# A change to a kernel

A Trainium2 kernel in raw Bass. Each change is traced through the code before it is run; then its result is given, and at the end why.

## The inputs

From the reference program:

~~~python
D_MODEL = 1024
BATCH = 1
SEQ = 1024
DEPTH = 1
DEC_BATCH = 1
DEC_SEQ = 256
PAST_LEN = 128
ATTN_WIDTH = D_MODEL // 2
RWKV_WIDTH = D_MODEL - ATTN_WIDTH
ATTN_HEADS = 4
ATTN_QK_DIM = ATTN_WIDTH // (2 * ATTN_HEADS)
ATTN_V_DIM = 2 * ATTN_QK_DIM
RWKV_HEAD = 64
RWKV_HEADS = RWKV_WIDTH // RWKV_HEAD
DECAY_LORA = 32
AAA_LORA = 32
GATE_LORA = 96
ATTN_COLS = 3 * ATTN_WIDTH
RWKV_COLS = 3 * RWKV_WIDTH + 2 * DECAY_LORA + 2 * AAA_LORA + GATE_LORA
IN_COLS = ATTN_COLS + RWKV_COLS
RWKV_SPLITS = tuple(int(s) for s in np.cumsum([RWKV_WIDTH] * 3 + [DECAY_LORA] * 2 + [AAA_LORA] * 2 + [GATE_LORA])[:-1])
N_EXPERTS = 16
EXPERT_FF = 2 * D_MODEL
CAPACITY_FACTOR = 2
Q_BLOCK = 128
NORM_EPS = 1e-6
GN_EPS = 64e-5
kernel_name = 'hybrid_diffattn_rwkv7_ec_encoder'
_drawn_inputs = setup_inputs
def setup_inputs(seed: int = 0) -> dict:
    key = jax.random.key(seed)
    ks = jax.random.split(key, 32)
    nrm = lambda i, shape, s: jax.random.normal(ks[i], shape, jnp.float32) * s
    L = DEPTH
    return {
        'x_prompt': nrm(0, (BATCH, SEQ, D_MODEL), 1.0),
        'x_sample': nrm(1, (DEC_BATCH, DEC_SEQ, D_MODEL), 1.0),
        'norm1_g': 1.0 + nrm(2, (L, D_MODEL), 0.02),
        'w_in': nrm(3, (L, D_MODEL, IN_COLS), D_MODEL ** -0.5),
        'lambda_qk': nrm(4, (L, 4, ATTN_QK_DIM), 0.1),
        'subln_g': 1.0 + nrm(5, (L, ATTN_V_DIM), 0.02),
        'shift_mu': jax.random.uniform(ks[6], (L, 2, RWKV_COLS), jnp.float32, 0.0, 0.5),
        'w0': jax.random.uniform(ks[7], (L, 2, RWKV_WIDTH), jnp.float32, -6.0, -0.5),
        'w2': nrm(8, (L, 2, DECAY_LORA, RWKV_WIDTH), 0.1 * DECAY_LORA ** -0.5),
        'a0': nrm(9, (L, 2, RWKV_WIDTH), 0.1),
        'a2': nrm(10, (L, 2, AAA_LORA, RWKV_WIDTH), 0.1 * AAA_LORA ** -0.5),
        'g2': nrm(11, (L, GATE_LORA, RWKV_WIDTH), GATE_LORA ** -0.5),
        'k_k': 0.85 + nrm(12, (L, RWKV_WIDTH), 0.02),
        'k_a': 1.0 + nrm(13, (L, RWKV_WIDTH), 0.02),
        'r_k': nrm(14, (L, RWKV_HEADS, RWKV_HEAD), 0.1),
        'lnx_w': 1.0 + nrm(15, (L, RWKV_WIDTH), 0.02),
        'lnx_b': nrm(16, (L, RWKV_WIDTH), 0.02),
        'w_out': nrm(17, (L, D_MODEL, D_MODEL), D_MODEL ** -0.5),
        'norm2_g': 1.0 + nrm(18, (L, D_MODEL), 0.02),
        'w_router': nrm(19, (L, D_MODEL, N_EXPERTS), D_MODEL ** -0.5),
        'w_gate': nrm(20, (L, N_EXPERTS, D_MODEL, EXPERT_FF), D_MODEL ** -0.5),
        'w_up': nrm(21, (L, N_EXPERTS, D_MODEL, EXPERT_FF), D_MODEL ** -0.5),
        'w_down': nrm(22, (L, N_EXPERTS, EXPERT_FF, D_MODEL), EXPERT_FF ** -0.5),
        'final_g': 1.0 + nrm(23, (D_MODEL,), 0.02),
    }
def setup_inputs(seed=0):
    import zlib
    import numpy as np
    out = dict(_drawn_inputs(seed))
    spreads = {}
    factors = {'lambda_qk': 5.417,
     'subln_g': 3.793,
     'w2': 8.0,
     'a0': 3.12,
     'a2': 3.612,
     'k_k': 5.205,
     'k_a': 4.886,
     'lnx_w': 4.621,
     'lnx_b': 7.245,
     'norm2_g': 4.31,
     'final_g': 2.903}
    for name, (base, spread) in spreads.items():
        noise = np.random.default_rng([zlib.crc32(name.encode()), seed]).standard_normal(out[name].shape)
        drawn = base * np.exp(spread * noise) if base else spread * noise
        out[name] = __import__('jax').numpy.asarray(drawn.astype(out[name].dtype))
    for name, factor in factors.items():
        out[name] = (out[name] * factor).astype(out[name].dtype)
    return out
~~~

## The kernel

This version passes the check below. Parts that the changes do not touch are left out, as marked.

~~~python
import math
from contextlib import ExitStack
import concourse.bass as bass
from concourse import mybir
import numpy as np
P = 128
D = 1024
KD = D // P
T0, T1 = 1024, 256
NT = T0 + T1
NTT = NT // P
HEADS_A = 4
AW = 512
RW = 512
RT = RW // P
# ... lines 16 to 19 left out
C = 64
NE = 16
FF = 2048
CAP0, CAP1 = 2 * T0 // NE, 2 * T1 // NE
SLOTS = CAP0 + CAP1
# ... lines 25 to 31 stand in the diff
P_MU = 0
P_W0 = P_MU + 2 * ZT
# ... lines 34 to 40 left out
BIAS_W = T0 + T0 - P
def build(nc, tokens, gains, sub_g, w_in, lam_qk, par, w2, a2, g2, w_out, w_router,
          w_gate, w_up, w_down, c_bias, c_mask, out):
# ... lines 44 to 52 left out
    with ExitStack() as ctx:
        def sb(name, shape, dt=F32):
            return ctx.enter_context(nc.sbuf_tensor(name, shape, dt))
# ... lines 56 to 63 stand in the diff
        small = sb("small", [P, 64])
        subg = sb("subg", [P, P])
        restart = sb("restart", [P, 2 * RT * C])
        g2s = sb("g2s", [GATE, RW])
        lamr = sb("lamr", [P, 384])
        arena = sb("arena", [P, 48140])
        def at(off, *dims):
            n = int(np.prod(dims))
            v = arena[:, off:off + n]
            if len(dims) == 1:
                return v
            if len(dims) == 2:
                return v.rearrange("p (a b) -> p a b", b=dims[1])
            if len(dims) == 3:
                return v.rearrange("p (a b c) -> p a b c", b=dims[1], c=dims[2])
            return v.rearrange("p (a b c d) -> p a b c d", b=dims[1], c=dims[2], d=dims[3])
        F16 = mybir.dt.float16
        W_SCALE = 256.0
        Q_SCALE = 0.125
        PRODUCTS = ((0, 0), (0, 1), (1, 0))
        A_, B_, C_, D_ = 0, 10240, 20480, 25600
        E_ = D_ + ZT * NT
# ... lines 86 to 101 left out
        ps = ctx.enter_context(nc.psum_tensor("ps", [P, 8 * 512], F32))
        carry = sb("carry", [P, 4])
        def bank(b, n=512):
            return ps[:, b * 512:b * 512 + n]
        sems = {}
        def sem(name):
            sems[name] = ctx.enter_context(nc.semaphore(name))
            return sems[name]
        consts_in = sem("consts_in")
        tables_in = sem("tables_in")
# ... lines 112 to 130 left out
        with nc.Block() as block:
            @block.sync
            def _(sp):
                sp.dma_start(ident[:, :], c_mask[:, 0:P]).then_inc(consts_in, 16)
# ... lines 135 to 146 left out
                sp.dma_start(onesbd[:, :], c_mask[:, P:2 * P]).then_inc(tables_in, 16)
# ... lines 148 to 155 stand in the diff
                        sp.wait_ge(w_in_split, 2 * j + b)
# ... lines 157 to 174 left out
            def _(act):
                act.wait_ge(eps_ready, 1)
                def pair(j):
                    for b in range(2):
# ... lines 179 to 181 left out
                        act.activation(small[:, 2 + b:3 + b], small[:, b:b + 1], ACT.Sqrt,
                                       bias=cst[:, 0:1], scale=1.0 / D).then_inc(rms_ready, 1)
# ... lines 184 to 190 left out
                def keep_v(j):
                    for b in range(2):
                        act.wait_ge(v_psum, 2 * j + b + 1)
                        act.activation(vt[:, ds(2 * j + b, 1), :].rearrange("p a b -> p (a b)"),
                                       bank(4 + b), ACT.Copy, scale=1.0 / W_SCALE).then_inc(v_ready, 1)
                def weights_hi(n, b):
                    act.wait_ge(w_in_in[b], 16 * n + 16)
                    act.activation(wb2[:, b, 0], wraw[b], ACT.Copy, scale=W_SCALE).then_inc(w_in_hi, 1)
                pair(0)
                act.wait_ge(wv_in, 16)
                act.activation(wv2[:, 0], wv, ACT.Copy, scale=W_SCALE).then_inc(w_in_hi, 1)
# ... lines 202 to 207 left out
                with act.Fori(0, ZT // 2) as j:
                    for b in range(2):
# ... lines 210 to 214 left out
                        act.activation(zpad[:, b, 2 + T0:2 + NT], ps[:, b * 2048 + T0:b * 2048 + NT],
                                       ACT.Copy, scale=1.0 / W_SCALE).then_inc(proj_out, 1)
                def keep_qk(j, b, more):
# ... lines 218 to 220 left out
                    act.activation(qk[:, 2 * j + b, :], ps[:, b * 2048:b * 2048 + NT], ACT.Copy,
                                   scale=(Q_SCALE if 2 * j + b < HEADS_A else 1.0) / W_SCALE).then_inc(proj_out, 1)
# ... lines 223 to 226 left out
            def _(v):
                v.memset(cst[:, 0:1], NORM_EPS)
                v.memset(carry[:, :], 0.0)
                v.memset(cst[:, 1:2], GN_EPS).then_inc(eps_ready, 1)
# ... lines 231 to 371 left out
        with nc.Block() as block:
# ... lines 373 to 392 left out
            def _(pe):
                pe.wait_ge(tables_in, 5 * 16)
# ... lines 395 to 414 left out
            def _(act):
# ... lines 416 to 419 left out
                for n, (what, f, d, _) in enumerate(items):
# ... lines 421 to 428 left out
                    else:
# ... lines 430 to 434 left out
                        else:
                            first = P_W0 if what == "sig" else P_A0
                            act.activation(oba[:, a % 2], src, ACT.Sigmoid,
                                           bias=pars[:, first + RT * d + f:first + RT * d + f + 1])
# ... lines 439 to 441 left out
            def _(v):
                v.memset(loraw, 0.0).then_inc(loraw_zero, 1)
                v.wait_ge(tables_in, 5 * 16)
# ... lines 445 to 448 left out
                v.tensor_reduce(small[:, 16:18], lamr[:, 256:384].rearrange("p (a b) -> p a b", b=64),
                                AX, ALU.add).then_inc(lam_dot, 1)
# ... lines 451 to 486 left out
        bias = [at(E_ + 2 * KD * P, BIAS_W)] + [at(A_ + 4096 + h * BIAS_W, BIAS_W) for h in range(HEADS_A - 1)]
# ... lines 488 to 496 left out
        NR = 5
# ... lines 498 to 512 left out
        with nc.Block() as block:
# ... lines 514 to 568 left out
            def _(act):
                def probs(u):
                    n = units[u][2]
                    for m in range(2):
                        act.wait_ge(scores_read, 2 * u + m + 1)
                        act.activation(sc[:, u % 2, m, 0:n], sc[:, u % 2, m, 0:n], ACT.Exp,
                                       bias=srow[:, u % NR, m:m + 1],
# ... lines 576 to 598 left out
                act.activation(ostat[:, 1], ostat[:, 0], ACT.Sqrt, bias=cst[:, 0:1],
                               scale=1.0 / P).then_inc(act_small, 1)
                for g, (h, u, w) in enumerate(TAIL):
                    act.wait_ge(oT_psum, g + 1)
                    act.copy(qk[:, h, u * P:(u + w) * P], bank(g % 4, w * P)).then_inc(oT_read, 1)
            @block.vector
            def _(v):
# ... lines 606 to 621 left out
                def difference(u):
# ... lines 623 to 631 left out
                    v.scalar_tensor_tensor(pd[:, u % 2, 0:n], sc[:, u % 2, 1, 0:n], r[:, 5:6],
                                           sc[:, u % 2, 0, 0:n], ALU.mult, ALU.add).then_inc(pd_ready, 1)
# ... lines 634 to 648 left out
                                               ALU.mult, ALU.mult).then_inc(on_ready, 1)
        yacc = at(B_ + RT * NT, RT, NT)
# ... lines 651 to 657 stand in the diff
        ext = [at(o2 + d * 5 * W, 5, W) for d in range(2)]
        o2 += 10 * W
        ar = [[at(o2 + (2 * d + b) * 2 * W, NI, 2, C) for b in range(2)] for d in range(2)]
        o2 += 8 * W
        bt = [at(o2 + d * W, NI, C) for d in range(2)]
        o2 += 2 * W
        kt = [at(o2 + d * W, NI, C) for d in range(2)]
# ... lines 665 to 691 stand in the diff
        assert o1 <= B_
        state = [sb(f"state{d}", [P, RT, C]) for d in range(2)]
        eb = sb("eb", [P, 2, 2, NI])
# ... lines 695 to 698 left out
        cum_ready = [sem(f"cum_ready{d}") for d in range(2)]
# ... lines 700 to 706 stand in the diff
        tok_read = [sem(f"tok_read{d}") for d in range(2)]
        inv_ready = [sem(f"inv_ready{d}") for d in range(2)]
        ax_psum = [sem(f"ax_psum{d}") for d in range(2)]
        prod_ready = [sem(f"prod_ready{d}") for d in range(2)]
        xax_psum = [sem(f"xax_psum{d}") for d in range(2)]
        state_ready = [sem(f"state_ready{d}") for d in range(2)]
        invT_final = [sem(f"invT_final{d}") for d in range(2)]
        g_psum = [sem(f"g_psum{d}") for d in range(2)]
        u_psum = [sem(f"u_psum{d}") for d in range(2)]
# ... lines 716 to 718 left out
        NPR = NL + 4
        TOKENS = {2: ((0, 0), (1, 0)), 3: ((0, 1), (1, 1)), 4: ((0, 2), (1, 2))}
        assert NL == 5
# ... lines 722 to 727 left out
        def place(d, c):
# ... lines 729 to 741 stand in the diff
                for g in range(NG):
# ... lines 743 to 750 left out
                    for d in range(2):
# ... lines 752 to 754 left out
                        sp.dma_start(flat(vb[d]).rearrange("p (a b) -> p a b", b=2 * C),
                                     feat[F_V:F_V + RT, :, first:first + 2 * C].rearrange("t p n -> p t n")
# ... lines 757 to 773 stand in the diff
                def at_bank(d, b, i, w=C):
                    o = (4 * d + b) * 512 + i * w
                    return ps[:, o:o + w]
# ... lines 777 to 782 stand in the diff
                        ins = pe.matmul(out[h], lhsT[h], ident[h, h], start=True, stop=True)
                    return ins
                def step(g):
                    par = g % 2
                    for b, x in ((0, bt), (2, kt)):
                        for d in range(2):
# ... lines 789 to 792 left out
                            for i in range(NI):
                                ins = heads(at_bank(d, b + i // 4, i % 4, 2 * C), x[d][:, i],
# ... lines 795 to 815 stand in the diff
                            x = (vb, bt, kt)[q][dt]
                            for i in range(NI):
                                ins = turned(at_bank(dt, 3, i), x[:, i])
                            ins.then_inc(tok_psum[dt], 1)
# ... lines 820 to 831 stand in the diff
                            pe.wait_ge(state_ready[d], 2 * g + c + 1)
                            if c == 0:
                                pe.wait_ge(tok_read[d], NTOK * (g + 1))
                            for f in range(RT):
                                i = 2 * f + place(d, c)
                                heads(at_bank(d, 3, f), ar[d][par][:, i, 0], state[d][:, f], stop=False)
                                ins = heads(at_bank(d, 3, f), km[d][:, i, 0], tokv[d][:, i], start=False)
                            ins.then_inc(g_psum[d], 1)
                        for d in range(2):
# ... lines 841 to 846 stand in the diff
                        for d in range(2):
                            for f in range(RT):
                                i = 2 * f + place(d, c)
                                heads(at_bank(d, 1, f), state[d][:, f], ar[d][par][:, i, 1], stop=False)
# ... lines 851 to 857 stand in the diff
                for g in range(NG):
                    step(g)
            @block.scalar
            def _(act):
                def decays(g, d):
                    cum, exc = ext[d][:, 0], cin[d][:, 3]
                    act.wait_ge(cum_ready[d], g + 1)
                    for slot, src, sign in (((1, exc, 1), (2, cum, -1)) if d == 0 else ((1, exc, -1), (2, exc, 1))):
                        act.activation(ext[d][:, slot], src, ACT.Exp, scale=sign * DECAY)
                    act.activation(eb[:, g % 2, d, :].unsqueeze(2),
                                   cum.rearrange("p (a b) -> p a b", b=C)[:, :, C - 1:C],
                                   ACT.Exp, scale=DECAY)
                    act.drain()
# ... lines 871 to 883 stand in the diff
                                     bank(4 * dt + 3)).then_inc(tok_read[dt], 1)
                    for c in range(2):
                        for d in range(2):
                            act.wait_ge(g_psum[d], 2 * g + c + 1)
                            act.copy(flat(gu[d]), bank(4 * d + 3, RT * C)).then_inc(prod_ready[d], 1)
                        for d in range(2):
                            act.wait_ge(u_psum[d], 2 * g + c + 1)
                            act.copy(flat(gu[d]), bank(4 * d, RT * C)).then_inc(prod_ready[d], 1)
# ... lines 892 to 900 left out
            def _(v):
# ... lines 902 to 909 left out
                def rates(g, d, part):
# ... lines 911 to 915 left out
                    elif part == 1:
                        v.scalar_tensor_tensor(
                            t2.rearrange("p (a b) -> p a b", b=2 * C), ic_.rearrange("p (a b) -> p a b", b=2 * C), -1.0,
                            pars[:, P_KA:P_KA + RT].unsqueeze(2).broadcast_to([P, RT, 2 * C]), ALU.add, ALU.mult)
                    else:
                        v.scalar_tensor_tensor(t2, t2, 1.0, k_, ALU.add, ALU.mult)
                def blocks(g, d):
                    r_, kk_ = cin[d][:, 0], cin[d][:, 2]
                    ea, er = (ext[d][:, 1 - d], ext[d][:, d])
                    ebk, t1, t2 = (ext[d][:, q] for q in range(2, 5))
                    par = g % 2
                    v.wait_ge(exp_ready[d], g + 1)
                    v.scalar_tensor_tensor(ar[d][par][:, :, 0], items(kk_), -1.0, items(ea), ALU.mult, ALU.mult)
                    v.tensor_tensor(ar[d][par][:, :, 1], items(r_), items(er), ALU.mult)
                    if g:
                        v.wait_ge(tok_psum[d], NTOK * g)
                    v.tensor_tensor(flat(bt[d]), t1, ebk, ALU.mult)
# ... lines 933 to 969 stand in the diff
                        if more:
                            for d in range(2):
                                if c == 0:
                                    running(g + 1, d)
                                else:
                                    blocks(g + 1, d)
                        for d in range(2):
                            v.wait_ge(y_psum[d], 2 * g + c + 1)
                            v.tensor_copy(carry[0:1, 0:1], carry[0:1, 1:2])
                            v.tensor_tensor(flat(state[d][:, :, :]), flat(state[d][:, :, :]),
                                            bank(4 * d + 2, RT * C), ALU.add)
                            first = tokens_of(g, d) + place(d, c) * C
                            y = yacc[:, :, first:first + C]
                            v.tensor_tensor(y, y, bank(4 * d + 1, RT * C).rearrange("p (a b) -> p a b", b=C), ALU.add)
                            v.drain().then_inc(y_read[d], 1)
                            if c == 1 and (not more or STEPS[g + 1][2] == 0):
                                if more:
                                    v.memset(flat(state[d][:, :, :]), 0.0)
                            else:
                                gn, cn = (g, c) if d == 0 else (g + c, 1 - c)
                                e = eb[:, gn % 2, d, :].rearrange("p (a b) -> p a b", b=2)
                                e = e[:, :, place(d, cn):place(d, cn) + 1]
# ... lines 992 to 998 stand in the diff
                    running(0, d)
# ... lines 1000 to 1003 left out
                for d in range(2):
                    v.drain().then_inc(state_ready[d], 1)
                    blocks(0, d)
# ... lines 1007 to 1029 left out
        HALF = T0 // 2
        aff = at(o_aff, HALF)[0:NROW]
        flip = at(o_aff + HALF, P)
# ... lines 1033 to 1049 left out
        with nc.Block() as block:
            @block.sync
            def _(sp):
# ... lines 1053 to 1055 left out
                    sp.dma_start(wo_raw[:, RT * b:RT * b + RT], w_out[RT * b * P:(RT * b + RT) * P]
                                 .rearrange("(k p) n -> p k n", p=P)).then_inc(wo_in[b], 16)
# ... lines 1058 to 1064 stand in the diff
                pool.wait_ge(post_in, 32)
                for f in range(RT - 1):
# ... lines 1067 to 1104 left out
            def _(act):
# ... lines 1106 to 1108 left out
                def root(f):
# ... lines 1110 to 1112 left out
                    act.activation(rstd[:, f % 2].rearrange("p a b -> p (a b)"),
                                   bank(3 + 4 * (f % 2), 2 * NTT), ACT.Sqrt, bias=cst[:, 1:2],
                                   scale=1.0 / C).then_inc(std_ready, 1)
                def weights_hi(first, end):
                    act.wait_ge(wo_in[first // RT], 16)
                    for k in range(first, end):
                        if k >= 2:
                            act.wait_ge(wo_lo, k - 1)
                        act.activation(wo2[:, k, 0], wo_raw[:, k], ACT.Copy, scale=W_SCALE).then_inc(wo_hi, 1)
# ... lines 1122 to 1133 left out
            def _(v):
                def centre(f):
                    v.wait_ge(sum_psum, f + 1)
                    v.scalar_tensor_tensor(yacc[:, f], ps[:, 0:NT], -1.0 / C, yacc[:, f],
                                           ALU.mult, ALU.add).then_inc(centred, 1)
# ... lines 1139 to 1142 left out
                def normed(f):
# ... lines 1144 to 1150 left out
                    v.scalar_tensor_tensor(y, y, pars[:, P_LB + f:P_LB + f + 1], bonus[:, f],
                                           ALU.add, ALU.add).then_inc(normed_ready, 1)
# ... lines 1153 to 1183 left out
        rms6_ready = sem("rms6_ready")
        h6_ready = sem("h6_ready")
# ... lines 1186 to 1193 left out
        def weight_chunk(k, e):
            if k < 16:
                w, rows, cols = (w_gate, w_up)[k // 2 % 2], k % 2 * (D // 2), k // 4 * 512
# ... lines 1197 to 1200 left out
        with nc.Block() as block:
            @block.sync
            def _(sp):
                for k in range(AHEAD):
                    sp.dma_start(slot(k), weight_chunk(k, 0)).then_inc(w_in_ring[k], 16)
                def store(j, b):
# ... lines 1207 to 1209 left out
                    sp.wait_ge(h6_ready, 2 * j + b + 1)
# ... lines 1211 to 1231 left out
            def _(pe):
                pe.drain().then_inc(out_psum, 2)
                pe.wait_ge(tables_in, 8 * 16)
# ... lines 1235 to 1241 left out
                def turn(t, b):
                    pe.wait_ge(h6_ready, t + 1)
# ... lines 1244 to 1276 left out
            def _(act):
                act.drain().then_inc(logit_read, 1)
                def root(t, b):
# ... lines 1280 to 1282 left out
                    act.activation(small[:, 2 + b:3 + b], small[:, b:b + 1], ACT.Sqrt,
                                   bias=cst[:, 0:1], scale=1.0 / D).then_inc(rms6_ready, 1)
                def keep(t, b):
# ... lines 1286 to 1289 left out
                    act.copy(logit[:, ds(t, 1)].rearrange("p a b -> p (a b)"),
                             bank(6, NE)).then_inc(logit_read, 1)
# ... lines 1292 to 1306 left out
            def _(v):
# ... lines 1308 to 1314 left out
                v.wait_ge(tables_in, 8 * 16)
                with v.Fori(0, NTT // 2) as j:
                    for b in range(2):
                        v.wait_ge(out_psum, 2 * j + b + 3)
                        v.wait_ge(x6_in[b], 16 * j + 16)
                        v.scalar_tensor_tensor(x6[:, b], ps[:, b * 1024:(b + 1) * 1024], 1.0 / W_SCALE,
                                               x6[:, b], ALU.mult, ALU.add).then_inc(x2_ready, 1)
                        v.wait_ge(rms6_ready, 2 * j + b + 1)
# ... lines 1323 to 1325 left out
                        v.scalar_tensor_tensor(h6[:, b], x6[:, b], small[:, 4 + b:5 + b], g2n,
                                               ALU.mult, ALU.mult).then_inc(h6_ready, 1)
# ... lines 1328 to 1391 left out
        with nc.Block() as block:
# ... lines 1393 to 1406 left out
            def _(pool):
# ... lines 1408 to 1416 left out
                def add_rows(e):
# ... lines 1418 to 1420 left out
                    for g, (src, n) in enumerate(((ye, CAP0), (ys, CAP1))):
                        pool.indirect_dma_start(resid[:, :],
                                                bass.IndirectOffsetOnAxis(ap=icol[0:n, 1, g:g + 1], axis=0),
                                                src[0:n], None, compute_op=ALU.add).then_inc(added, 16)
# ... lines 1425 to 1435 left out
            def _(pe):
# ... lines 1437 to 1442 left out
                pe.matmul(bank(1, 2 * NE), flip, picked[:, :, 32:32 + NE], start=True, stop=True).then_inc(vi_psum, 1)
# ... lines 1444 to 1503 left out
            def _(act):
                def hi(k, e, pieces):
                    for q in pieces:
                        if q == 0:
                            act.wait_ge(w_in_ring[k % RING], 16 * (NK // RING) * e + 16 * (k // RING + 1))
                        act.activation(split[k % SPLIT][:, q * PW:(q + 1) * PW], ring[k % RING][:, q * PW:(q + 1) * PW],
                                       ACT.Copy, scale=W_SCALE).then_inc(w_hi, 1)
# ... lines 1511 to 1522 left out
                def expert(e, last):
                    for n in range(NFT):
                        act.wait_ge(gu_psum, NFT * e + (n + 1))
                        act.wait_ge(hid_ready, NFT * e + (n + 1))
                        act.activation(sil[:, n % 2], ps[:, (n % 2) * 512:(n % 2) * 512 + SLOTS],
                                       ACT.Silu, scale=1.0 / W_SCALE).then_inc(silu_ready, 1)
# ... lines 1529 to 1541 left out
                    act.activation(ys[0:CAP1], ys[0:CAP1], ACT.Copy, scale=gate_e[0:CAP1, 1:2]).then_inc(y_gated, 1)
# ... lines 1543 to 1552 left out
            def _(v):
# ... lines 1554 to 1627 left out
                v.tensor_tensor(isel[:, 0, 0:NE], which[:, 1], ps[:, 512 + NE:512 + 2 * NE], ALU.add)
# ... lines 1629 to 1642 left out
        gf = at(D_ + 4 * D, D)
        jf = at(D_ + 5 * D, D)
# ... lines 1645 to 1652 stand in the diff
            def _(sp):
                for b in range(NTT // 2):
                    sp.dma_start(xf[:, 2 * b:2 * b + 2], resid[2 * b * P:(2 * b + 2) * P, :]
                                 .rearrange("(t p) n -> p t n", p=P)).then_inc(XF[b][0], 16)
# ... lines 1657 to 1663 stand in the diff
            def _(act):
                for t in range(NTT):
                    act.wait_ge(XF[t // 2][0], XF[t // 2][1] + 16)
# ... lines 1667 to 1682 stand in the diff
    cols = [row == col, block]
    row, col = row % C, np.arange(C)[None, :]
# ... lines 1685 to 1695 stand in the diff
    import concourse.bacc as bacc
    from concourse.bass_utils import run_bass_kernel_spmd
    x = {k: np.asarray(v) for k, v in inputs.items()}
    def tiles(a, n):
        a = a.reshape(-1, a.shape[-1])
        full = np.zeros((a.shape[0], n * P), np.float32)
        full[:, :a.shape[1]] = a
        return full.reshape(-1, P).T
    par = np.concatenate([tiles(x["shift_mu"][0], ZT)] + [tiles(x[k][0], RT) for k in ("w0", "a0")]
                         + [tiles(x[k][0].reshape(1, RW), RT) for k in ("k_k", "k_a", "r_k", "lnx_w", "lnx_b")], axis=1)
    dist = np.abs(np.arange(P)[:, None] - (np.arange(BIAS_W)[None, :] - (T0 - P))).astype(np.float32)
    arrays = {
        "tokens": np.concatenate([x["x_prompt"][0], x["x_sample"][0]], axis=0),
        "gains": np.stack([x["norm1_g"][0], x["norm2_g"][0], x["final_g"]]),
# ... lines 1710 to 1728 left out
~~~

## The check

Each version is built for the chip and then run in the instruction-level simulator with its race detector on. The run must end, and the outputs must be finite and agree with the reference within bounds. A version can fail by a data race, a semaphore race, a deadlock, NaN or inf, wrong values, a read of memory that it has not written, or a refusal by the build. The simulator fills memory that was never written with NaN and refuses most reads of bytes that still belong to an earlier tile.

## Change 1, to the kernel above

~~~diff
--- before.py
+++ after.py
@@ -25,7 +25,9 @@
 LAMBDA_INIT = 0.8 - 0.6 * math.exp(-0.3 * 0)
 NORM_EPS, GN_EPS = 1e-6, 64e-5
 DECAY = -math.exp(-0.5)
-LEVELS = (1, 2, 4, 8, 16, 32)
+LEVELS = (1, 2, 4, 8, 16)
+HB = C // 2
+N_LVL = 2 * len(LEVELS) + 1
 CHUNKS = ((0, 512), (512, 512), (1024, 256))
 F_R, F_K, F_V, F_KK, F_SIG, F_IC, F_BONUS, F_GATE = 0, 4, 8, 12, 16, 24, 32, 36
 N_FEAT = 40
@@ -56,8 +58,7 @@
         ident = sb("ident", [P, P])
         onesbd = sb("onesbd", [P, P])
         causal = sb("causal", [P, 2, 2 * C])
-        lvl = sb("lvl", [P, 2, len(LEVELS), C])
-        ident2 = sb("ident2", [P, C])
+        lvl = sb("lvl", [P, N_LVL, HB])
         pars = sb("pars", [P, N_PAR])
         muc = sb("muc", [P, ZT])
         cst = sb("cst", [P, 4])
@@ -148,8 +149,8 @@
                 sp.dma_start(subg[:, :], sub_g.partition_broadcast(P)).then_inc(tables_in, 16)
                 sp.dma_start(causal[:, :, :].rearrange("p a b -> p (a b)"),
                              c_mask[:, 2 * P:2 * P + 4 * C]).then_inc(tables_in, 16)
-                sp.dma_start(lvl[:, :, :, :].rearrange("p a b c -> p (a b c)"),
-                             c_mask[:, 2 * P + 4 * C:2 * P + (4 + 2 * len(LEVELS)) * C]).then_inc(tables_in, 16)
+                sp.dma_start(lvl[:, :, :].rearrange("p a b -> p (a b)"),
+                             c_mask[:, 2 * P + 4 * C:2 * P + 4 * C + N_LVL * HB]).then_inc(tables_in, 16)
                 sp.dma_start(lamr[:, 0:256], lam_qk.partition_broadcast(P)).then_inc(tables_in, 16)
                 with sp.Fori(1, (ZT - 2) // 2) as j:
                     for b in range(2):
@@ -651,7 +652,8 @@
         R1, R2 = A_, C_
         NI = 2 * RT
         W = NI * C
-        NL = len(LEVELS) - 1
+        WH = NI * HB
+        NL = len(LEVELS)
         o2 = R2
         cin = [at(o2 + d * 5 * W, 5, W) for d in range(2)]
         o2 += 10 * W
@@ -665,27 +667,31 @@
         o2 += 2 * W
         vb = [at(o2 + d * W, NI, C) for d in range(2)]
         o2 += 2 * W
-        bm = [at(o2 + d * 2 * W, NI, 2, C) for d in range(2)]
-        o2 += 4 * W
+        bm = [at(o2 + d * W, NI, C) for d in range(2)]
+        o2 += 2 * W
         km = [at(o2 + d * 2 * W, NI, 2, C) for d in range(2)]
         o2 += 4 * W
-        inv = [at(o2 + d * W, NI, C) for d in range(2)]
-        o2 += 2 * W
         invT = [at(o2 + d * W, NI, C) for d in range(2)]
         o2 += 2 * W
-        prod_a = at(o2, 2 * (NL - 1), NI, C)
-        o2 += 2 * (NL - 1) * W
+        pair_diag = [at(o2 + d * WH, NI, HB) for d in range(2)]
+        o2 += 2 * WH
+        pair_off = [at(o2 + d * WH, NI, HB) for d in range(2)]
+        o2 += 2 * WH
+        inv = [at(o2 + d * WH, NI, HB) for d in range(2)]
+        o2 += 2 * WH
+        invT_diag = [at(o2 + d * WH, NI, HB) for d in range(2)]
+        o2 += 2 * WH
+        prods = at(o2, 2 * NL, NI, HB)
+        o2 += 2 * NL * WH
         assert o2 <= E_ + 2 * KD * P + 2 * (NT + 3)
         o1 = R1
-        alv = [at(o1 + d * NL * W, NL, NI, C) for d in range(2)]
-        o1 += 2 * NL * W
+        alv = [at(o1 + d * (NL - 1) * WH, NL - 1, NI, HB) for d in range(2)]
+        o1 += 2 * (NL - 1) * WH
         tokb = [at(o1 + d * W, NI, C) for d in range(2)]
         o1 += 2 * W
         tokk = [at(o1 + d * W, NI, C) for d in range(2)]
         o1 += 2 * W
         tokv = [at(o1 + d * W, NI, C) for d in range(2)]
-        o1 += 2 * W
-        prod_b = at(o1, 2, NI, C)
         o1 += 2 * W
         gu = [at(o1 + d * RT * C, RT, C) for d in range(2)]
         o1 += 2 * RT * C
@@ -700,7 +706,9 @@
         exp_ready = [sem(f"exp_ready{d}") for d in range(2)]
         bd_ready = [sem(f"bd_ready{d}") for d in range(2)]
         pairs_psum = [sem(f"pairs_psum{d}") for d in range(2)]
+        diag_read = [sem(f"diag_read{d}") for d in range(2)]
         masks_ready = [sem(f"masks_ready{d}") for d in range(2)]
+        diag_kept = [sem(f"diag_kept{d}") for d in range(2)]
         first_psum = [sem(f"first_psum{d}") for d in range(2)]
         lvl_masked = [sem(f"lvl_masked{d}") for d in range(2)]
         tok_psum = [sem(f"tok_psum{d}") for d in range(2)]
@@ -729,13 +737,23 @@
             return c if d == 0 else 1 - c
         def flat(x):
             return x.rearrange("p a b -> p (a b)")
+        Q = [slice(HB * q, HB * q + HB) for q in range(4)]
+        def early(d, h):
+            return 2 * h + d
+        def late(d, h):
+            return 2 * h + 1 - d
         def prod(d, l):
-            return prod_a[:, 2 * (l - 1) + d] if l < NL else prod_b[:, d]
+            return prods[:, 2 * (l - 1) + d]
         def half_of(x, l, second):
             m = LEVELS[l]
             return x.rearrange("p (a w b) -> p a w b", w=2, b=m)[:, :, int(second)]
         def packed(x, l):
             return x.rearrange("p (a b) -> p a b", b=LEVELS[l])
+        def pair_banks(d, b):
+            return ps[:, (4 * d + b) * 512:(4 * d + b + 2) * 512]
+        def pair_block(d, q, s):
+            x = pair_banks(d, 0)[Q[q]].rearrange("p (a w b) -> p a w b", w=2, b=C)
+            return x[:, :, 0, s * HB:(s + 1) * HB]
         with nc.Block() as block:
             @block.sync
             def _(sp):
@@ -757,17 +775,29 @@
                                      ).then_inc(vb_in[d], 16)
             @block.gpsimd
             def _(pool):
-                pool.memset(prod_a.rearrange("p l a b -> p (l a b)"), 0.0)
-                pool.memset(prod_b.rearrange("p l a b -> p (l a b)"), 0.0)
+                pool.memset(prods.rearrange("p l a b -> p (l a b)"), 0.0)
+                for d in range(2):
+                    pool.memset(flat(invT[d]), 0.0)
                 pool.memset(yacc.rearrange("p a b -> p (a b)"), 0.0).then_inc(zeroed, 1)
+                def masked(g, d, levels):
+                    pool.wait_ge(diag_read[d], g + 1)
+                    for l in levels:
+                        pool.tensor_tensor(alv[d][:, l - 1], pair_diag[d],
+                                           lvl[:, NL * d + l:NL * d + l + 1, :].broadcast_to([P, NI, HB]),
+                                           ALU.mult).then_inc(lvl_masked[d], 1)
+                def keep_diag(g, d):
+                    pool.wait_ge(inv_ready[d], NL * g + NL)
+                    if g:
+                        pool.wait_ge(u_psum[d], 2 * g)
+                    for q in range(4):
+                        ins = pool.tensor_copy(invT[d][Q[q], :, q % 2 * HB:(q % 2 + 1) * HB], invT_diag[d][Q[q]])
+                    ins.then_inc(diag_kept[d], 1)
                 for g in range(NG):
-                    for levels in ((1,), range(2, NL + 1)):
+                    for levels in ((1,), range(2, NL)):
                         for d in range(2):
-                            pool.wait_ge(masks_ready[d], 3 * g + 2)
-                            for l in levels:
-                                pool.tensor_tensor(alv[d][:, l - 1], bm[d][:, :, 0],
-                                                   lvl[:, d, l:l + 1, :].broadcast_to([P, NI, C]),
-                                                   ALU.mult).then_inc(lvl_masked[d], 1)
+                            masked(g, d, levels)
+                    for d in range(2):
+                        keep_diag(g, d)
             @block.tensor
             def _(pe):
                 H = (slice(0, C), slice(C, 2 * C))
@@ -777,6 +807,14 @@
                 def heads(out, lhsT, rhs, start=True, stop=True):
                     for h in H:
                         ins = pe.matmul(out[h], lhsT[h], rhs[h], start=start, stop=stop)
+                    return ins
+                def blocks(out, lhsT, rhs):
+                    for q in Q:
+                        ins = pe.matmul(out[q], lhsT[q], rhs[q], start=True, stop=True)
+                    return ins
+                def blocks_turned(out, lhsT):
+                    for q in Q:
+                        ins = pe.matmul(out[q], lhsT[q], ident[q, q], start=True, stop=True)
                     return ins
                 def turned(out, lhsT):
                     for h in H:
@@ -795,21 +833,28 @@
                                             ar[d][par][:, i].rearrange("p a b -> p (a b)"))
                             ins.then_inc(pairs_psum[d], 1)
                     for d in range(2):
-                        pe.wait_ge(masks_ready[d], 3 * g + 2)
+                        pe.wait_ge(masks_ready[d], 2 * g + 1)
                         for i in range(NI):
-                            ins = turned(at_bank(d, 0, i), invT[d][:, i])
+                            ins = blocks_turned(at_bank(d, 0, i, HB), invT_diag[d][:, i])
                         ins.then_inc(first_psum[d], 1)
                     for l in range(1, NL + 1):
                         for d in range(2):
                             pe.wait_ge(inv_ready[d], NL * g + l)
-                            pe.wait_ge(lvl_masked[d], NL * g + l)
+                            if l < NL:
+                                pe.wait_ge(lvl_masked[d], (NL - 1) * g + l)
                             for i in range(NI):
-                                ins = heads(packed(at_bank(d, 0, i, C // 2), l), alv[d][:, l - 1, i],
-                                            half_of(inv[d][:, i], l, d == 1))
+                                if l < NL:
+                                    ins = blocks(packed(at_bank(d, 0, i, HB // 2), l), alv[d][:, l - 1, i],
+                                                 half_of(inv[d][:, i], l, d == 1))
+                                else:
+                                    for h in range(2):
+                                        e, t = Q[early(d, h)], Q[late(d, h)]
+                                        ins = pe.matmul(at_bank(d, 0, i, HB)[t], pair_off[d][e, i], inv[d][e, i],
+                                                        start=True, stop=True)
                             ins.then_inc(ax_psum[d], 1)
                         for dt, q in TOKENS.get(l, ()):
                             if q == 0:
-                                pe.wait_ge(masks_ready[dt], 3 * g + 3)
+                                pe.wait_ge(masks_ready[dt], 2 * g + 2)
                                 pe.wait_ge(vb_in[dt], 16 * g + 16)
                             else:
                                 pe.wait_ge(tok_read[dt], NTOK * g + q)
@@ -820,12 +865,19 @@
                         for d in range(2):
                             pe.wait_ge(prod_ready[d], NPR * g + l)
                             if l == 1:
-                                pe.wait_ge(masks_ready[d], 3 * g + 3)
+                                pe.wait_ge(masks_ready[d], 2 * g + 2)
                             for i in range(NI):
                                 x = prod(d, l)[:, i]
                                 if l < NL:
-                                    heads(packed(at_bank(d, 1, i, C // 2), l), invT[d][:, i], half_of(x, l, d == 1))
-                                ins = heads(packed(at_bank(d, 2, i, C // 2), l), x, half_of(invT[d][:, i], l, d == 0))
+                                    blocks(packed(at_bank(d, 1, i, HB // 2), l), invT_diag[d][:, i],
+                                           half_of(x, l, d == 1))
+                                    ins = blocks(packed(at_bank(d, 2, i, HB // 2), l), x,
+                                                 half_of(invT_diag[d][:, i], l, d == 0))
+                                else:
+                                    for h in range(2):
+                                        e, t = Q[early(d, h)], Q[late(d, h)]
+                                        ins = pe.matmul(at_bank(d, 2, i, HB)[e], x[t], invT_diag[d][t, i],
+                                                        start=True, stop=True)
                             ins.then_inc(xax_psum[d], 1)
                     for c in range(2):
                         for d in range(2):
@@ -841,6 +893,7 @@
                             pe.wait_ge(prod_ready[d], NPR * g + NL + 2 * c + 1)
                             if c == 0:
                                 pe.wait_ge(invT_final[d], g + 1)
+                                pe.wait_ge(diag_kept[d], g + 1)
                             for f in range(RT):
                                 ins = heads(at_bank(d, 0, f), invT[d][:, 2 * f + place(d, c)], gu[d][:, f])
                             ins.then_inc(u_psum[d], 1)
@@ -851,7 +904,7 @@
                                 heads(at_bank(d, 1, f), tokv[d][:, i], km[d][:, i, 1], start=False, stop=False)
                                 if f == 0:
                                     pe.wait_ge(prod_ready[d], NPR * g + NL + 2 * c + 2)
-                                heads(at_bank(d, 1, f), gu[d][:, f], bm[d][:, i, 1], start=False)
+                                heads(at_bank(d, 1, f), gu[d][:, f], bm[d][:, i], start=False)
                                 heads(at_bank(d, 2, f), tokb[d][:, i], gu[d][:, f], stop=False)
                                 ins = heads(at_bank(d, 2, f), tokk[d][:, i], tokv[d][:, i], start=False)
                             ins.then_inc(y_psum[d], 1)
@@ -871,13 +924,22 @@
                     act.activation(cum, cum, ACT.Exp, scale=(DECAY if d == 0 else -DECAY)).then_inc(exp_ready[d], 1)
                 def step(g):
                     for d in range(2):
+                        act.wait_ge(pairs_psum[d], 2 * g + 1)
+                        for q in range(4):
+                            ins = act.copy(pair_diag[d][Q[q]], pair_block(d, q, q % 2))
+                        ins.then_inc(diag_read[d], 1)
+                    for d in range(2):
                         act.wait_ge(first_psum[d], g + 1)
-                        act.copy(flat(inv[d]), bank(4 * d)).then_inc(inv_ready[d], 1)
+                        act.copy(flat(inv[d]), bank(4 * d, WH)).then_inc(inv_ready[d], 1)
                     for l in range(1, NL + 1):
                         for d in range(2):
                             act.wait_ge(ax_psum[d], NL * g + l)
-                            act.copy(half_of(flat(prod(d, l)), l, d == 1),
-                                     packed(bank(4 * d, W // 2), l)).then_inc(prod_ready[d], 1)
+                            if l < NL:
+                                ins = act.copy(half_of(flat(prod(d, l)), l, d == 1),
+                                               packed(bank(4 * d, WH // 2), l))
+                            else:
+                                ins = act.copy(flat(prod(d, l)), bank(4 * d, WH))
+                            ins.then_inc(prod_ready[d], 1)
                         for dt, q in TOKENS.get(l, ()):
                             act.wait_ge(tok_psum[dt], NTOK * g + q + 1)
                             act.copy(flat((tokv, tokb, tokk)[q][dt]),
@@ -933,37 +995,48 @@
                     v.tensor_tensor(flat(kt[d]), t2, ebk, ALU.mult)
                     v.drain().then_inc(bd_ready[d], 1)
                     v.drain().then_inc(cin_free[d], 1)
-                def pair_banks(d, b):
-                    return ps[:, (4 * d + b) * 512:(4 * d + b + 2) * 512]
-                def mask_pairs(d, m, b):
-                    v.tensor_tensor(m[d].rearrange("p a b c -> p a (b c)"),
-                                    pair_banks(d, b).rearrange("p (a b) -> p a b", b=2 * C),
+                def start_inverse(g, d):
+                    v.wait_ge(diag_read[d], g + 1)
+                    v.tensor_tensor(inv[d], pair_diag[d],
+                                    lvl[:, NL * d:NL * d + 1, :].broadcast_to([P, NI, HB]), ALU.mult)
+                    v.drain()
+                    v.tensor_tensor(invT_diag[d], inv[d],
+                                    lvl[:, 2 * NL:2 * NL + 1, :].broadcast_to([P, NI, HB]), ALU.add)
+                    v.drain().then_inc(masks_ready[d], 1)
+                def read_pairs(g, d):
+                    v.wait_ge(pairs_psum[d], 2 * g + 1)
+                    v.tensor_tensor(bm[d], pair_banks(d, 0).rearrange("p (a w b) -> p a w b", w=2, b=C)[:, :, 1],
+                                    causal[:, d:d + 1, C:2 * C].broadcast_to([P, NI, C]), ALU.mult)
+                    for h in range(2):
+                        v.tensor_copy(pair_off[d][Q[early(d, h)]], pair_block(d, early(d, h), 1 - d))
+                def mask_kt(g, d):
+                    v.wait_ge(pairs_psum[d], 2 * g + 2)
+                    v.tensor_tensor(km[d].rearrange("p a b c -> p a (b c)"),
+                                    pair_banks(d, 2).rearrange("p (a b) -> p a b", b=2 * C),
                                     causal[:, d:d + 1, :].broadcast_to([P, NI, 2 * C]), ALU.mult)
                     v.drain().then_inc(masks_ready[d], 1)
                 def step(g):
                     more = g + 1 < NG
                     for d in range(2):
-                        v.wait_ge(pairs_psum[d], 2 * g + 1)
-                        v.tensor_tensor(inv[d], pair_banks(d, 0).rearrange("p (a w b) -> p a w b", w=2, b=C)[:, :, 0],
-                                        lvl[:, d, 0:1, :].broadcast_to([P, NI, C]), ALU.mult)
-                        v.drain()
-                        v.tensor_tensor(invT[d], inv[d], ident2[:, :].unsqueeze(1).broadcast_to([P, NI, C]),
-                                        ALU.add)
-                        v.drain().then_inc(masks_ready[d], 1)
+                        read_pairs(g, d)
+                        start_inverse(g, d)
                     for d in range(2):
-                        mask_pairs(d, bm, 0)
-                    for d in range(2):
-                        v.wait_ge(pairs_psum[d], 2 * g + 2)
-                        mask_pairs(d, km, 2)
+                        mask_kt(g, d)
                     for l in range(1, NL + 1):
                         for d in range(2):
                             v.wait_ge(xax_psum[d], NL * g + l)
                             if l < NL:
                                 x = half_of(flat(inv[d]), l, d == 1)
-                                v.tensor_tensor(x, x, packed(bank(4 * d + 1, W // 2), l), ALU.add)
-                            x = half_of(flat(invT[d]), l, d == 0)
-                            v.tensor_tensor(x, x, packed(bank(4 * d + 2, W // 2), l), ALU.add)
-                            v.drain().then_inc(inv_ready[d] if l < NL else invT_final[d], 1)
+                                v.tensor_tensor(x, x, packed(bank(4 * d + 1, WH // 2), l), ALU.add)
+                                x = half_of(flat(invT_diag[d]), l, d == 0)
+                                v.tensor_tensor(x, x, packed(bank(4 * d + 2, WH // 2), l), ALU.add)
+                                v.drain().then_inc(inv_ready[d], 1)
+                            else:
+                                for h in range(2):
+                                    e = Q[early(d, h)]
+                                    v.tensor_copy(invT[d][e, :, (1 - d) * HB:(2 - d) * HB],
+                                                  bank(4 * d + 2, WH)[e].rearrange("p (a b) -> p a b", b=HB))
+                                v.drain().then_inc(invT_final[d], 1)
                             if more and 2 <= l <= 4:
                                 rates(g + 1, d, l - 2)
                     for c in range(2):
@@ -992,7 +1065,6 @@
                                 v.tensor_tensor(state[d][:, :, :], state[d][:, :, :],
                                                 e.broadcast_to([P, RT, C]), ALU.mult)
                             v.drain().then_inc(state_ready[d], 1)
-                v.tensor_tensor(ident2[:, :], ident[:, 0:C], ident[:, C:2 * C], ALU.add)
                 for d in range(2):
                     v.memset(flat(state[d][:, :, :]), 0.0)
                 for d in range(2):
@@ -1058,7 +1130,7 @@
                 for b in range(2):
                     sp.dma_start(x6[:, b], tokens[b * P:(b + 1) * P, :]).then_inc(x6_in[b], 16)
                 sp.dma_start(g2n, gains[1:2, :].partition_broadcast(P)).then_inc(tables_in, 16)
-                sp.dma_start(flip, c_mask[:, 2 * P + (4 + 2 * len(LEVELS)) * C:]).then_inc(tables_in, 16)
+                sp.dma_start(flip, c_mask[:, 2 * P + 4 * C + N_LVL * HB:]).then_inc(tables_in, 16)
                 sp.dma_start(wr, w_router.rearrange("(k p) n -> p k n", p=P)).then_inc(tables_in, 16)
             @block.gpsimd
             def _(pool):
@@ -1645,8 +1717,6 @@
         xf_in = sem("xf_in")
         XF = [(x_in[0], 16 * (NTT // 2)), (x_in[1], 16 * (NTT // 2)), (x6_in[0], 16 * (NTT // 2)),
               (x6_in[1], 16 * (NTT // 2)), (xf_in, 0)]
-        rmsf = sem("rmsf")
-        yf_ready = sem("yf_ready")
         out_stored = sem("out_stored")
         with nc.Block() as block:
             @block.sync
@@ -1657,7 +1727,7 @@
                     if b == 0:
                         sp.dma_start(gf, gains[2:3, :].partition_broadcast(P)).then_inc(tables_in, 16)
                 for t in range(NTT):
-                    sp.wait_ge(yf_ready, t + 1)
+                    sp.wait_ge(h6_ready, NTT + t + 1)
                     sp.dma_start(out[t * P:(t + 1) * P, :], xf[:, t]).then_inc(out_stored, 16)
                 sp.wait_ge(out_stored, 16 * NTT)
             @block.scalar
@@ -1667,16 +1737,16 @@
                     act.activation(jf, xf[:, t], ACT.Square, accum_out=small[:, t:t + 1])
                     act.drain()
                     act.activation(small[:, 16 + t:17 + t], small[:, t:t + 1], ACT.Sqrt,
-                                   bias=cst[:, 0:1], scale=1.0 / D).then_inc(rmsf, 1)
+                                   bias=cst[:, 0:1], scale=1.0 / D).then_inc(rms6_ready, 1)
             @block.vector
             def _(v):
                 v.wait_ge(tables_in, 9 * 16)
                 for t in range(NTT):
-                    v.wait_ge(rmsf, t + 1)
+                    v.wait_ge(rms6_ready, NTT + t + 1)
                     v.reciprocal(small[:, 32 + t:33 + t], small[:, 16 + t:17 + t])
                     v.drain()
                     v.scalar_tensor_tensor(xf[:, t], xf[:, t], small[:, 32 + t:33 + t], gf,
-                                           ALU.mult, ALU.mult).then_inc(yf_ready, 1)
+                                           ALU.mult, ALU.mult).then_inc(h6_ready, 1)
 def masks():
     row, col = np.arange(P)[:, None], np.arange(P)[None, :]
     block = row // C == col // C
@@ -1685,11 +1755,13 @@
     for d in range(2):
         before = row < col if d == 0 else row > col
         cols += [before, before | (row == col)]
+    row, col = np.arange(P)[:, None] % HB, np.arange(HB)[None, :]
     for d in range(2):
         for m in LEVELS:
             same = row // (2 * m) == col // (2 * m)
             first, second = (row, col) if d == 0 else (col, row)
             cols.append(same & (first % (2 * m) < m) & (second % (2 * m) >= m))
+    cols.append(row == col)
     cols.append(np.eye(P)[::-1])
     return np.concatenate([c.astype(np.float32) for c in cols], axis=1)
 def kernel(**inputs):
~~~

### Trace

1. Hunks in order.
- `LEVELS` loses 32; `HB` = 32, `N_LVL` = 11.
- `lvl` becomes [P, 11, 32]; `ident2` goes; its DMA reads 352 columns.
- `NL` stays 5; `WH` = 256. The arena is relaid: `bm`, `pair_diag`, `pair_off`, `inv`, `invT_diag`, `prods`, `alv`.
- Semaphores `diag_read` and `diag_kept` are added, two each.
- Helpers `Q`, `early`, `late`, `pair_banks`, `pair_block` are added.
- Pool zeroes `invT`, masks `alv` from `pair_diag`, and copies diagonal blocks into `invT`.
- PE inverts in 32x32 blocks in banks 4d..4d+2; level 5 joins the halves.
- ACT copies `pair_diag` out of banks 4d and 4d+1.
- DVE reads the same two banks in `read_pairs`, then runs `start_inverse` and `mask_kt`; `masks_ready` falls to two per group.
- `flip` moves in `c_mask`; the final block reuses `rms6_ready` and `h6_ready`.
- `masks()` emits the narrower tables.

2. Table layout. Ten level masks of 32 columns, then `row == col`, make 352 = `N_LVL * HB`. The slice for d is `NL * d + l`, 0..4 or 5..9, and 10 is the identity. `flip` starts at 2P + 4C + 352, where the reversed eye was appended. The layouts agree.

3. Arena. `NI` = 8, W = 512. From `bm` on, the old total was 4+4+2+2+8 = 20W. The new one is 2+4+2+4·1+5 = 17W, since four pairs of WH make 4W and ten WH make 5W. R1 drops `alv` from 10W to 4W and loses `prod_b`. Both regions shrink, so the asserts hold.

4. Is the inverse still right? For d=0, `early` is quadrant 2h and `late` 2h+1. `pair_block(d, early, 1)` holds rows j in the early half and columns i in the late half. Level 5 gives `out[t]` = pair_off[e].T @ inv[e], that is A_te·inv_e. Then x[t].T @ invT_diag[t] gives (inv_t A_te inv_e).T on partitions e. DVE puts it at columns (1-d)*HB = 32..63. For d=1 early is 2h+1, the block is column half 0, and the destination is columns 0..31. Pool fills column half q%2, and the last quarter stays at the memset zero. The algebra holds both ways.

5. Shapes in the level loop. At l=1, m=2: `packed(at_bank(d,0,i,16), 1)` is [P,8,2], and `half_of(inv[:, i])` is [P,8,2]. At l=4, m=16: both are [P,1,16]. ACT reads 128 columns, 8 items of 16. At l=5 it copies 256 columns on all partitions. The early quadrants of bank 4d were written by `blocks_turned` across all 256 columns, so nothing unwritten is read, and only `x[t]` is used afterwards. `prod(d,5)` is index 8+d, inside ten.

6. Tile positions. Blocks start at 0, 32, 64, 96; the Trainium skill's tensor engine page names those four as legal. Could two row tiles meet in one bank and quadrant? In `blocks`, q goes to q. At level 5 row e goes to column t, with one writer per quadrant, and the earlier level was drained through `prod_ready` or `inv_ready`. No meeting occurs.

7. Counts. `inv_ready`: ACT 1 plus DVE 4 = 5 = `NL`; Pool waits 5g+5, reached by DVE's l=4 drain after `invT_diag` is updated. `lvl_masked`: one plus three = 4 = NL-1; PE waits 4g+l. `masks_ready`: `start_inverse` and `mask_kt`, waits 2g+1 and 2g+2. For g=0 these are 1, 2; for g=1, 3, 4. `prod_ready` still receives 5+4 = `NPR`. All targets are reachable.

8. Reuse across groups. Pool's `keep_diag` for g≥1 waits `u_psum` 2g, so both earlier uses of `invT` are over. PE waits `diag_kept` g+1 before using it. DVE overwrites `invT_diag` for g+1 only after `y_psum` of g, which lies behind that PE wait. `pair_diag` is rewritten after pairs of g+1, later in PE order than every `lvl_masked` wait of g. `pair_off`, `bm` and `alv` also sit behind new `pairs_psum` values. PE may overwrite bank 4d after `masks_ready` 2g+1, which follows `read_pairs` and the `diag_read` wait. Writes are ordered against reads.

9. One increment ends four copies on ACT and on Pool. ACT's queue is strict FIFO. On Pool, each core works its own partitions in order and completion needs all eight, so the last copy's completion covers the earlier ones.

10. Do ACT and DVE share a bank? ACT: `act.wait_ge(pairs_psum[d], 2 * g + 1)` and then `act.copy(pair_diag[d][Q[q]], pair_block(d, q, q % 2))`. DVE: `v.wait_ge(pairs_psum[d], 2 * g + 1)` and then `v.tensor_tensor(bm[d], pair_banks(d, 0)...)`. At g=0, d=0 both wait for 1, released by the same matmul. ACT's q=0 copy reads columns 0..31 of each item on partitions 0..31, over banks 0 and 1. DVE reads columns 64..127 of each item on all partitions of banks 0 and 1. Columns differ, but bank and quadrant are the same.

11. Does a later wait separate them? `diag_read` is awaited only in `start_inverse`, after `read_pairs`. ACT waits on nothing DVE does between its pairs wait and its copies. The removed code had DVE as sole reader of the pairs; ACT reached bank 4d only after `first_psum`, behind PE's wait on the masks. At d=1, banks 4 and 5, DVE may be delayed by the `diag_read` wait of d=0, but no edge separates it from ACT's d=1 copies. Every group repeats the pattern. The Trainium skill's PSUM page says that ScalarE and VectorE reading one bank and quadrant together raise a collision, read against read and disjoint columns included, and return wrong data. This suspicion does not close.

12. Final block. The phase 6 loop leaves `h6_ready` at 10; the waits start at NTT+1 = 11. `rms6_ready` is used the same way. Each has one incrementing engine. The semaphore total grows by two and cannot be formed from printed lines.

13. Weighing. Values, counts, space and reuse all trace well. The one unordered pair is ACT's `pair_block` copy against DVE's `bm` read on banks 4d and 4d+1, from group 0. It writes no shared byte, so it matters only as a bank conflict; a detector that ignores read against read would let the version through. The forecast is a PSUM bank conflict, held with moderate confidence.

Verdict before the run: it fails with a data race (chance of passing: 45 in 100).

### Result

The version failed with a data race.

~~~text
PsumBankConflict: PSUM bank conflict (core 0): Activation READ(ps) and the earlier DVE READ(ps) both use PSUM bank 0, partitions 0-31, and nothing orders them: the earlier instruction is DVE instruction #735 and engine Activation is only synchronized with DVE instructions through #729.
Prior Instruction I-18885 : DVE TensorCopy out=[dt.float32@arena_set+42496:[[48140, 32], [1, 256]]] in=[dt.float32@ps_set+32:[[4096, 32], [128, 8], [1, 32]]] 
Current Instruction I-18116 : ACT TensorCopy wait:S[pairs_psum0]>=1 out=[dt.float32@arena_set+41984:[[48140, 32], [1, 256]]] in=[dt.float32@ps_set:[[4096, 32], [128, 8], [1, 32]]] 
~~~

## Trying a fix

Steps 10 and 11 found this. DVE #735, the `pair_off` copy, and the Activation `pair_diag` copy share bank 0, partitions 0-31; Activation knows DVE only through #729. `read_pairs` must wait for `diag_read[d]` before its first PSUM read, which also covers banks 1, 4 and 5.

~~~diff
--- before.py
+++ after.py
@@ -1006,4 +1006,5 @@
                 def read_pairs(g, d):
                     v.wait_ge(pairs_psum[d], 2 * g + 1)
+                    v.wait_ge(diag_read[d], g + 1)
                     v.tensor_tensor(bm[d], pair_banks(d, 0).rearrange("p (a w b) -> p a w b", w=2, b=C)[:, :, 1],
                                     causal[:, d:d + 1, C:2 * C].broadcast_to([P, NI, C]), ALU.mult)
~~~

DVE now reads both pair banks only after the last of ACT's four copies, for each d and group. ACT's copies wait only for `pairs_psum`, and `start_inverse` already needed the same `diag_read` count, so no cycle or new count arises. PE reuses the banks behind `masks_ready`. Space is unchanged. The remaining risk is a second fault hidden so far in the new inverse or in the reused final semaphores. Chance of passing: 84 in 100.

The patched version passed the check.

The pass confirms that the missing order was the whole fault the check could see. The patched version was not run on a chip. The added wait cures the fault and gives up only the overlap of the two engines' reads. The wait in `start_inverse` is now redundant. Making ACT wait instead would need a new signal after `read_pairs`, since `masks_ready` comes behind `diag_read`.

## Why change 1 failed

The rule, from the message and the Trainium skill's PSUM page, is that two engines on one bank and quadrant must be ordered, reads included, though no byte is shared. Before the change DVE alone read the pair banks, and ACT reached bank 4d only behind PE's wait on the masks.

A chip would be harmed when the reads overlap: the page measured ACT and DVE reads of one bank and quadrant raising the error and returning wrong data. Not run on a chip here.

The trace in hindsight. Steps 10 and 11 decided it.

Step 11 is false in "`diag_read` is awaited only in `start_inverse`": Pool's `masked` awaits it too. Among DVE's lines the statement holds, so the conclusion stands.

Step 13 is false in "The one unordered pair is ACT's `pair_block` copy against DVE's `bm` read". The two `pair_off` copies per d are equally unordered, and the message names the first of them. Step 10 also leaves them out.

Step 9 is false in "each core works its own partitions". The cores count from the start partition, so cores 0 and 1 do all four 32-partition copies. Its conclusion survives, because the same two cores take them in order.

The result settles step 13's doubt: the detector does object to read against read. Step 12 rests on left-out lines for part of the `h6_ready` and `rms6_ready` counts; the patched version passed with them as they stand.

To carry over. When a change gives a second engine an access to PSUM banks that another engine already reads or writes, check that a wait orders the two by bank and 32-partition quadrant, even for disjoint columns and even where both only read. A shared producer semaphore releases both and orders neither.
